# A change to a kernel

A Trainium2 kernel in raw Bass. Each change is traced through the code before it is run; then its result is given, and at the end why.

## The inputs

From the reference program:

~~~python
D_MODEL = 2048
BATCH = 1
SEQ = 256
DEPTH = 1
HEAD_DIM = 128
A_HEADS = 8
A_WIDTH = A_HEADS * HEAD_DIM
IDX_HEADS = 16
IDX_DIM = 64
TOPK_MAX = 256
B_HEADS = 4
B_WIDTH = B_HEADS * 2 * HEAD_DIM
Q_BLOCK = 128
ROPE_THETA = 10000.0
NORM_EPS = 1e-6
SUBLN_EPS = 1e-5
SPLIT_SIZES = (
    A_WIDTH, A_WIDTH, A_WIDTH, A_WIDTH,
    IDX_HEADS * IDX_DIM, IDX_DIM, IDX_HEADS,
    B_WIDTH, B_WIDTH, B_WIDTH, B_WIDTH,
    D_MODEL, D_MODEL,
)
IN_COLS = sum(SPLIT_SIZES)
kernel_name = 'hybrid_dsa_diffattn_gated_merge'
_drawn_inputs = setup_inputs
def setup_inputs(seed: int = 0) -> dict:
    key = jax.random.key(seed)
    ks = jax.random.split(key, 16)
    f32 = jnp.float32
    x = jax.random.normal(ks[0], (BATCH, SEQ, D_MODEL), f32)
    positions = jnp.broadcast_to(jnp.arange(SEQ, dtype=jnp.int32), (BATCH, SEQ))
    norm_gain = 1.0 + 0.02 * jax.random.normal(ks[1], (DEPTH, D_MODEL), f32)
    w_in = jax.random.normal(ks[2], (DEPTH, D_MODEL, IN_COLS), f32) * D_MODEL ** -0.5
    a_q_gain = 1.0 + 0.02 * jax.random.normal(ks[3], (DEPTH, HEAD_DIM), f32)
    a_k_gain = 1.0 + 0.02 * jax.random.normal(ks[4], (DEPTH, HEAD_DIM), f32)
    b_q_gain = 1.0 + 0.02 * jax.random.normal(ks[5], (DEPTH, HEAD_DIM), f32)
    b_k_gain = 1.0 + 0.02 * jax.random.normal(ks[6], (DEPTH, HEAD_DIM), f32)
    lambda_q1 = 0.1 * jax.random.normal(ks[7], (DEPTH, HEAD_DIM), f32)
    lambda_k1 = 0.1 * jax.random.normal(ks[8], (DEPTH, HEAD_DIM), f32)
    lambda_q2 = 0.1 * jax.random.normal(ks[9], (DEPTH, HEAD_DIM), f32)
    lambda_k2 = 0.1 * jax.random.normal(ks[10], (DEPTH, HEAD_DIM), f32)
    b_subln_gain = 1.0 + 0.02 * jax.random.normal(ks[11], (DEPTH, 2 * HEAD_DIM), f32)
    w_o_a = jax.random.normal(ks[12], (DEPTH, A_WIDTH, D_MODEL), f32) * A_WIDTH ** -0.5
    w_o_b = jax.random.normal(ks[13], (DEPTH, B_WIDTH, D_MODEL), f32) * B_WIDTH ** -0.5
    w_out = jax.random.normal(ks[14], (DEPTH, D_MODEL, D_MODEL), f32) * D_MODEL ** -0.5
    return {'x': x, 'positions': positions, 'norm_gain': norm_gain, 'w_in': w_in,
            'a_q_gain': a_q_gain, 'a_k_gain': a_k_gain, 'b_q_gain': b_q_gain, 'b_k_gain': b_k_gain,
            'lambda_q1': lambda_q1, 'lambda_k1': lambda_k1, 'lambda_q2': lambda_q2, 'lambda_k2': lambda_k2,
            'b_subln_gain': b_subln_gain, 'w_o_a': w_o_a, 'w_o_b': w_o_b, 'w_out': w_out}
def setup_inputs(seed=0):
    import zlib
    import numpy as np
    out = dict(_drawn_inputs(seed))
    spreads = {}
    factors = {'norm_gain': 4.18,
     'a_q_gain': 8.0,
     'a_k_gain': 8.0,
     'b_q_gain': 8.0,
     'b_k_gain': 8.0,
     'lambda_k1': 57.728,
     'lambda_q2': 7.039,
     'lambda_k2': 4.773,
     'b_subln_gain': 27.199,
     'lambda_q1': 8.0}
    for name, (base, spread) in spreads.items():
        noise = np.random.default_rng([zlib.crc32(name.encode()), seed]).standard_normal(out[name].shape)
        drawn = base * np.exp(spread * noise) if base else spread * noise
        out[name] = __import__('jax').numpy.asarray(drawn.astype(out[name].dtype))
    for name, factor in factors.items():
        out[name] = (out[name] * factor).astype(out[name].dtype)
    return out
~~~

## The kernel

This version passes the check below. Parts that the changes do not touch are left out, as marked.

~~~python
from contextlib import ExitStack
import concourse.bass as bass
from concourse import mybir
from concourse.alu_op_type import AluOpType as ALU
ACT = mybir.ActivationFunctionType
F32 = mybir.dt.float32
F32R = mybir.dt.float32r
I32 = mybir.dt.int32
P = 128
D = 2048
S = 256
LAST_PIECES = ((0, slice(0, 512)), (1, slice(0, 256)), (1, slice(256, 512)))
RT = S // P
KT = D // P
HD = 128
IDX_HEADS, IDX_DIM = 16, 64
TOPK = S // 4
A_HEADS, B_HEADS = 8, 4
NORM_EPS, SUBLN_EPS = 1e-6, 1e-5
LAMBDA_INIT = 0.2
SCALE = HD ** -0.5
IDX_SCALE = IDX_HEADS ** -0.5 * IDX_DIM ** -0.5
CW = 512
BLOCK = 32
# ... lines 25 to 31 stand in the diff
WARM_UP = 9
KIWI = IDX_DIM + IDX_HEADS
IDX_W = (384, 384, 256 + KIWI)
IDX_BLOCKS = tuple(w // P for w in IDX_W)
A_W = A_HEADS * HD
COL = {}
_at = 0
for _name, _width in (("qa", A_W), ("ka", A_W), ("va", A_W), ("ga", A_W), ("qi", A_W), ("kiwi", KIWI),
                      ("qb", A_W), ("kb", A_W), ("vb", A_W), ("gb", A_W), ("ma", D), ("mb", D)):
    COL[_name] = _at
    _at += _width
IN_COLS = _at
C_QK, C_V, C_G, C_M = 3, 11, 15, 19
# ... lines 45 to 50 left out
U_A = U_TOPK + CK
U_B = U_A + 4 * A_HEADS
# ... lines 53 to 63 left out
PACKED = 2
FIRST_UNITS = tuple((c, i) for i in range(CK) for c in range(PACKED))
FIRST_END = 2 * CK - 1
assert IDX_W[0] == IDX_W[1]
def chunk_end(c):
    return FIRST_END if isinstance(c, int) and c == 0 else c * CK + CK
# ... lines 70 to 77 stand in the diff
    at = (c - C_INDEX) % 2 * CK + i
    h = at - 1 if at <= 4 else at // 2 + 1 if at % 2 == 0 else None
    if at == 0 or h is None or h >= 8:
        return None
    return (c - C_INDEX) // 2 * 8 + h
def index_homes(c, h):
    h = h % 8
    wide = (chunk_bank(c + 1), chunk_bank(c + 1) + 1, 4, 5)[h // 4 * 2 + h % 2]
    return (6 + h % 2, h // 2 * P), (wide, h // 2 % 2 * S)
def chunk_bank(c):
    return 6 if c == PACKED else 2 * ((c + 1) % 2)
def build_layer(nc, x, x_columns, positions, w_in, a_q_gain, a_k_gain, b_q_gain, b_k_gain,
# ... lines 90 to 92 left out
    with ExitStack() as ctx:
        place = [-(-nc.sbuf_base // 64) * 64]
        def sb(name, shape, dt=F32, at=None):
            size = 4
            for n in shape[1:]:
                size *= n
            offset = place[0] if at is None else at
            if at is None:
                place[0] += -(-size // 64) * 64
                assert place[0] <= nc.sbuf_usable_end, (name, place[0])
            return nc.alloc_sbuf_tensor_at(name, shape, dt, offset=offset)
        def sem(name):
            return ctx.enter_context(nc.semaphore(name))
        raw = sb("raw", [P, RING, 2, CW])
        hi = sb("hi", [P, RING, 2, CW], F32R)
        lo = sb("lo", [P, RING, 2, CW], F32R)
        hT_hi = sb("hT_hi", [P, KT, S], F32R)
        hT_lo_flat = sb("hT_lo", [P, KT * LO_W + P // 2], F32R)
        hT_lo = hT_lo_flat[:, 0:KT * LO_W].rearrange("p (k n) -> p k n", n=LO_W)
        def lo_rows(k, r):
            return hT_lo[:, k, r * LO_STEP:r * LO_STEP + P]
        def packed_rows(k):
            return hT_lo[:, k, P // 2:P // 2 + P]
# ... lines 116 to 122 stand in the diff
        v_at = place[0]
        v = sb("v", [P, RT, 2 * A_W])
        v_r = sb("v_r", [P, RT, 2 * A_W], F32R, at=v_at)
        g_at = place[0]
        g = sb("g", [P, RT, 2 * A_W])
        g_r = sb("g_r", [P, RT, 2 * A_W], F32R, at=g_at)
        m_at = place[0]
        m = sb("m", [P, RT, 2 * D])
        m_r = sb("m_r", [P, RT, 2 * D], F32R, at=m_at)
        xt = sb("xt", [P, X_FRONT + KT * S], at=m_at)
        gainT, freq = xt[:, 0:KT], xt[:, KT:X_FRONT]
        K_LO, Q_LO, K_FIRST = slice(0, S), slice(S, S + P), slice(S + P, CW)
        K_LO_0, K_LO_1 = slice(0, P), slice(P, S)
        def of_map(t, part, home):
            return home[:, t % 2, t // 2 * CW + part.start:t // 2 * CW + part.stop]
        def of_four(n, part, home):
            maps = home[:, :, :].rearrange("p r (j s) -> p j r s", s=CW)
            first = {0: 0, 1: 0, 2: 4, 3: 4}[(n - C_QK) // 2] + 2 * ((n - C_QK) % 2)
            return maps[:, first:first + 2, :, part]
# ... lines 142 to 144 left out
        def x_tile(k):
            return xt[:, X_FRONT + k * S:X_FRONT + (k + 1) * S]
        vb_hi = qk_hi[:, 0:8, :].rearrange("p (r b) s -> p r (b s)", r=RT)
        vb_lo = v_r[:, :, A_W:2 * A_W]
        ident_r = sb("ident_r", [P, P], F32R)
        stage_at = place[0]
        stage = sb("stage", [P, RT, CW])
        stage_r = sb("stage_r", [P, RT, CW], F32R, at=stage_at)
        roped_at = place[0]
        roped = sb("roped", [P, RT, CW])
        roped_r = sb("roped_r", [P, RT, CW], F32R, at=roped_at)
        swapped_at = place[0]
        swapped = sb("swapped", [P, RT, CW])
        swapped_r = sb("swapped_r", [P, RT, CW], F32R, at=swapped_at)
        turned_home = nc.dram_tensor("turned", (P, RT * CW), F32, kind="Internal").ap()
        turned_rows = turned_home.rearrange("(q j) (c n) -> c j q n", j=BLOCK, c=P // BLOCK)
        def blocks_of(t):
            return t[:, :, :].rearrange("p r (b c i) -> p c (r b) i", c=P // BLOCK, i=BLOCK)
        landing = v[:, 0, A_W:2 * A_W]
        KEPT = 8 * 16
# ... lines 165 to 171 stand in the diff
        def by_three(t):
            return t.rearrange("p b (q i) -> p b q i", i=BLOCK)
        def columns_of(r):
            return landing.rearrange("p (q r a b i) -> p r a b q i", q=P // BLOCK, r=RT, a=2, i=BLOCK)[:, r]
# ... lines 176 to 179 left out
        def four_blocks(first):
            return qkT[:, first:first + 4, :].rearrange("p b s -> p (b s)")
# ... lines 182 to 189 left out
        QB_COLS = 3 * P
# ... lines 191 to 196 left out
        probsT = [work_flat[2][:, i * QB_COLS:(i + 1) * QB_COLS] for i in range(2)]
# ... lines 198 to 216 left out
        ss_x, ms_x, rstd = small[:, 0:2], small[:, 2:4], small[:, 4:6]
        ss_h, ms_h, r_h = small[:, 8:16], small[:, 16:24], small[:, 24:32]
        lam_s, lam_e, neg_lam = small[:, 32:34], small[:, 34:36], small[:, 36:37]
        max_s, neg_max, sum_p = small[:, 40:44], small[:, 44:48], small[:, 48:52]
        inv_p, mix = small[:, 52:56], small[:, 56:58]
# ... lines 222 to 237 left out
        tab_ci = g[:, 1, 0:128].rearrange("p (r d) -> p r d", r=RT)
        tab_si = g[:, 1, 128:256].rearrange("p (r d) -> p r d", r=RT)
        ps = ctx.enter_context(nc.psum_tensor("ps", [P, 8, CW], F32))
        T0, S0 = 4, 6
# ... lines 242 to 245 left out
        raw_landed = [sem(f"raw_landed_{i}") for i in range(RING)]
# ... lines 247 to 255 left out
        chunk_out, tail_out = sem("chunk_out"), sem("tail_out")
# ... lines 257 to 259 left out
        lam_sums, lam_exps = sem("lam_sums"), sem("lam_exps")
        x_squares, rstd_ready = sem("x_squares"), sem("rstd_ready")
        h_squares, r_h_ready, rope_done = sem("h_squares"), sem("r_h_ready"), sem("rope_done")
        qk_turned, turned_kept, turned_back = sem("qk_turned"), sem("turned_kept"), sem("turned_back")
        qkT_ready, qk_lo_ready = sem("qkT_ready"), sem("qk_lo_ready")
        index_turns, indexT_ready, index_lo_ready = sem("index_turns"), sem("indexT_ready"), sem("index_lo_ready")
        index_kept, index_back = ([sem(f"index_{what}_{n}") for n in range(C_QK)] for what in ("kept", "back"))
        idx_scores, idx_relu, idx_added = sem("idx_scores"), sem("idx_relu"), sem("idx_added")
        scores, neg_max_ready, probs_ready = sem("scores"), sem("neg_max_ready"), sem("probs_ready")
        probsT_psum, probsT_ready, heads_psum, og_ready = (sem("probsT_psum"), sem("probsT_ready"),
                                                           sem("heads_psum"), sem("og_ready"))
# ... lines 271 to 281 left out
        def _(sp):
            def load_x(j):
                at = slice(X_FRONT + X_CUTS[j] * S, X_FRONT + X_CUTS[j + 1] * S)
                sp.dma_start(xt[:, at], x_columns[:, at]).then_inc(x_landed[j], 16)
            def load_x_own(part):
                r, at = part // 2, slice((part % 2) * (D // 2), (part % 2 + 1) * (D // 2))
                sp.dma_start(x_own[:, r, at], x_rows[:, r, at]).then_inc(x_own_landed[r], 16)
# ... lines 289 to 294 left out
            def load(slot, u, weights, k0, col, width=CW):
                if not isinstance(u, int) or u >= RING:
                    sp.wait_ge(lo_ready, u - (RING - 1))
                src = weights[0][k0 * P:(k0 + 2) * P, bass.ds(col, width)].rearrange("(k p) n -> p k n", p=P)
                sp.dma_start(raw[:, slot, :, 0:width], src).then_inc(raw_landed[slot], 16)
            def load_chunk(c, col, width=CW):
                for i in range(CK):
                    load(i % RING, c * CK + i, w_in, 2 * i, col, width)
# ... lines 303 to 310 left out
            for u in range(EARLY, 2 * CK):
# ... lines 312 to 314 left out
                load(u % RING, u, w_in, 2 * i, COL["qi"] + c * IDX_W[0], IDX_W[0])
                if u == EARLY + 1:
                    sp.dma_start(pos_i[:, :], positions).then_inc(phases_landed, 16)
                if (c, i) in X_OWN_AFTER:
                    load_x_own(X_OWN_AFTER.index((c, i)))
# ... lines 320 to 322 left out
            for c, col in ((2, COL["qi"] + IDX_W[0] + IDX_W[1]),):
                for i in range(CK):
                    load(i % RING, c * CK + i, w_in, 2 * i, col, IDX_W[c])
                    if (c, i) in X_OWN_AFTER:
# ... lines 327 to 335 stand in the diff
            with sp.Fori(0, 8) as n:
                load_chunk(n + C_M, n * CW + COL["ma"])
            def load_projections(n):
                for b, weights in enumerate((w_o_a, w_o_b)):
                    for i in range(4):
                        load(i, n * 8 + (U_O + 4 * b + i), weights, 2 * i, n * CW)
            load_projections(0)
            sp.wait_ge(split_lo, 16)
            sp.dma_start(g[:, :, :], x_rows).then_inc(res_landed, 16)
            with sp.Fori(1, 4) as n:
                load_projections(n)
            with sp.Fori(0, 4) as n:
                for i in range(CK):
                    load(i % RING, n * CK + (U_W + i), w_out, 2 * i, n * CW)
            for n in range(3):
                sp.wait_ge(tail_out, 8 + n + 1)
                sp.dma_start(out_rows[:, :, n * CW:(n + 1) * CW],
                             g[:, :, n * CW:(n + 1) * CW]).then_inc(out_landed, 16)
            for n, (r, cols) in enumerate(LAST_PIECES):
# ... lines 355 to 357 left out
                sp.wait_ge(tail_out, 11 + n + 1)
                sp.dma_start(out_rows[:, r, at], g[:, r, at]).then_inc(out_landed, 16)
            sp.wait_ge(out_landed, (3 + len(LAST_PIECES)) * 16)
        @block.gpsimd
        def _(pool):
# ... lines 363 to 376 left out
            def mark(ins):
                ins.then_inc(pool_wrote, 1)
                wrote[0] = wrote[0] + 1
            def settle():
                pool.wait_ge(pool_wrote, wrote[0])
# ... lines 382 to 396 left out
            settle()
            for source, part, left in ((ang, TWO_PI_1, red2), (red2, TWO_PI_2, red3), (red3, TWO_PI_3, red4)):
                mark(ts(turns, red1, -part, None, ALU.mult))
                settle()
                mark(tt(left, turns, source, ALU.add))
                settle()
            mark(ts(ang, red4, PI_BELOW, -PI_BELOW, ALU.min, ALU.max))
            settle()
            mark(ts(turns, ang, 0.0, None, ALU.max))
            mark(ts(red1, ang, 0.0, None, ALU.min))
            settle()
            tt(absr, turns, red1, ALU.subtract).then_inc(reduced, 1)
            pool.wait_ge(sin_ready, 2)
            mark(ts(nsin_t, sin_t, -1.0, None, ALU.mult))
            settle()
            rows = [[t[:, r * 64:(r + 1) * 64] for t in (cos_t, nsin_t, sin_t)] for r in range(RT)]
            for r, (c_r, *s_r) in enumerate(rows):
                for b in range(2):
                    half_b = slice(b * 32, b * 32 + 32)
                    nc.gpsimd.tensor_copy(tab_ci[:, r, half_b], c_r[:, 0:64:2]).then_inc(index_tables_ready, 1)
# ... lines 417 to 422 stand in the diff
                    tt(tab_c[:, :, r, half_b], gains[:, :, half_b],
                       c_r.unsqueeze(1).to_broadcast(half_shape), ALU.mult).then_inc(tables_ready, 1)
                    tt(tab_s[:, :, r, half_b], gains[:, :, other],
                       s_r[b].unsqueeze(1).to_broadcast(half_shape), ALU.mult).then_inc(tables_ready, 1)
            ts(sub_gain[:, :], sub_gain[:, :], 1.0 - LAMBDA_INIT, None, ALU.mult).then_inc(tables_ready, 1)
            pool.wait_ge(x_squares, RT)
            root(rstd, ms_x, ss_x, D, RT, NORM_EPS).then_inc(rstd_ready, 1)
            def keep_index(t):
                pool.wait_ge(index_turns, t + 1)
                pool.dma_start(index_home[t], index_turned[t]).then_inc(index_kept[t], 16)
            keep_index(0)
            keep_index(1)
# ... lines 435 to 443 stand in the diff
                        to = index_landing[t][c * BLOCK:(c + 1) * BLOCK, :]
                        pool.dma_start(to.rearrange("j (q n) -> j q n", q=P // BLOCK), index_rows[c]
                                       ).then_inc(index_back[t], 16)
                pool.wait_ge(qk_turned, n + 1)
                pool.dma_start(turned_home, swapped[:, :, :].rearrange("p r n -> p (r n)")).then_inc(turned_kept, 16)
                pool.wait_ge(turned_kept, 16 * n + 16)
                if n == 0:
                    pool.wait_ge(lam_sums, 1)
                else:
                    pool.wait_ge(qk_lo_ready, n)
                for c in range(P // BLOCK):
                    to = landing[c * BLOCK:(c + 1) * BLOCK, :]
                    pool.dma_start(to.rearrange("j (q n) -> j q n", q=P // BLOCK), turned_rows[c]).then_inc(turned_back, 16)
# ... lines 457 to 465 left out
            for h in range(B_HEADS):
# ... lines 467 to 472 left out
                root(r_o, ms_o, ss_o, 2 * HD, RT, SUBLN_EPS).then_inc(r_o_ready, 1)
# ... lines 474 to 480 left out
            for n in range(3):
                pool.wait_ge(merged_turned, n + 1)
                pool.wait_ge(turned_back, 64 * n + 4 * KEPT)
# ... lines 484 to 487 left out
                for c in range(P // BLOCK):
                    to = roped[c * BLOCK:(c + 1) * BLOCK, :, :].rearrange("j r n -> j (r n)")
                    pool.dma_start(to.rearrange("j (q n) -> j q n", q=P // BLOCK), turned_rows[c]).then_inc(turned_back, 16)
        @block.tensor
        def _(pe):
# ... lines 493 to 527 left out
            def w_in_unit(c, i, bank, width=CW):
                if not isinstance(c, int) or c >= 2:
                    if i == 0 and not (isinstance(c, int) and c == PACKED):
                        pe.wait_ge(chunk_out, c - 1)
# ... lines 532 to 553 left out
            def index_scores(c):
                eight = INDEX_CHUNKS.index(c)
                if eight == 0:
                    pe.wait_ge(indexT_ready, C_QK)
                    pe.wait_ge(index_lo_ready, C_QK)
                else:
                    pe.wait_ge(idx_relu, 8)
                pe.wait_ge(chunk_out, c)
# ... lines 562 to 585 left out
            def weighted_values(pT, bank, col, width):
                o = ps[:, bank, :]
                mm(o[:, 0:width], pT[:, 0:P], v[:, 0, col:col + width], start=True, stop=True)
                mm(o[:, width:2 * width], pT[:, P:2 * P], v[:, 0, col:col + width], start=True, stop=False)
                mm(o[:, width:2 * width], pT[:, 2 * P:3 * P], v[:, 1, col:col + width],
                   start=False, stop=True).then_inc(heads_psum, 1)
            def split_values(hi_T, col):
# ... lines 593 to 600 left out
                ins.then_inc(heads_psum, 1)
            for c in range(C_V, C_O):
                for i in range(CK):
# ... lines 604 to 606 left out
                    if c - 1 in INDEX_CHUNKS and i == 0:
                        pe.wait_ge(idx_relu, 8 * INDEX_CHUNKS.index(c - 1) + 4)
                    if U_A <= u < U_B:
                        h, step = divmod(u - U_A, 4)
                        if step == 0:
                            if h < 2:
                                pe.wait_ge(idx_relu, IDX_HEADS)
                                pe.wait_ge(ident_ready, 1)
                                pe.wait_ge(qkT_ready, 8)
# ... lines 616 to 626 stand in the diff
                        h, step = divmod(u - U_B, 8)
                        if step == 0:
                            pe.wait_ge(og_ready, A_HEADS + h)
                            for n in range(2):
                                qk_scores(A_HEADS + 2 * h + n, QB + 2 * h + n, KB + 2 * h + n, S0 + n)
                        if step == 4:
                            pe.wait_ge(mixed, h + 1)
                            transpose_probs(probs_r[0], h)
                        if step == 5:
# ... lines 636 to 638 left out
                            split_values(pT_hi[h % 2], 2 * h * HD)
# ... lines 640 to 644 left out
            def projections(n):
                for branch in range(2):
                    for i in range(4):
                        first = isinstance(n, int)
                        if i == 0 and first:
                            pe.wait_ge(chunk_out, C_O - 1 + branch)
                            pe.wait_ge(split_lo, 8 + 4 * (branch + 1))
                        if i == 0 and not first:
                            pe.wait_ge(tail_out, n * 2 + (branch - 1))
# ... lines 654 to 699 left out
        def _(act):
# ... lines 701 to 721 left out
            def gated_hi(a, r):
                if a == 0 and r == 0:
                    act.wait_ge(heads_psum, A_HEADS + B_HEADS)
# ... lines 725 to 728 left out
            def make_hi(u, slot, turn, width=CW):
                act.wait_ge(raw_landed[slot], turn * 16 + 16)
                if not isinstance(u, int) or u >= RING:
                    act.wait_ge(unit_done, u - (RING - 1))
# ... lines 733 to 736 left out
            def chunk_to(c, dst, func=ACT.Copy, bank=None, width=CW):
# ... lines 738 to 744 left out
                if isinstance(c, int) and c == C_QK - 1:
                    for r in range(RT):
                        ins = activation(kst[:, r, :], ps[:, bank + r, width:width + KIWI], func)
                ins.then_inc(chunk_out, 1)
            def index_chunk(n):
                if n > 0:
                    act.wait_ge(rope_done, n)
                width = IDX_BLOCKS[n] * P
                chunk_to(n, lambda r: stage[:, r, 0:width], width=width)
            def qk_chunk(n, bank):
                act.wait_ge(rope_done, n)
                chunk_to(n, lambda r: stage[:, r, :], bank=bank)
                act.wait_ge(chunk_out, n + 1)
                if n > C_QK:
                    act.wait_ge(turned_kept, 16 * (n - C_QK))
                for r in range(RT):
                    for h in range(4):
                        at = slice(h * HD, (h + 1) * HD)
                        j = 4 * r + h
                        ins = activation(swapped[:, r, at], stage[:, r, at], ACT.Square,
                                         accum_out=ss_h[:, j:j + 1])
                ins.then_inc(h_squares, 1)
            def qkT_out(n):
                act.wait_ge(turned_back, 64 * (n - C_QK) + 64)
                if (n - C_QK) // 2 % 2 == 0:
                    activation(by_blocks(of_blocks(n, slice(P, S), qk_hi)), columns_of(1), ACT.Copy)
                    activation(by_blocks(of_blocks(n, slice(0, P), qkT)), columns_of(0),
                               ACT.Copy).then_inc(qkT_ready, 1)
                else:
                    for r in range(RT):
                        activation(by_blocks(of_blocks(n, slice(r * P, (r + 1) * P), qk_hi)), columns_of(r), ACT.Copy)
                    activation(by_blocks(of_four(n, K_FIRST, m)), columns_of(0), ACT.Copy).then_inc(qkT_ready, 1)
            def index_T_out(n):
                act.wait_ge(index_back[n], 64)
                first, blocks = QI + sum(IDX_BLOCKS[:n]), IDX_BLOCKS[n]
                activation(by_three(qk_hi[:, first:first + blocks, P:S]), index_columns(n, 1)[:, 0:blocks], ACT.Copy)
                ins = activation(by_three(qkT[:, first:first + blocks, 0:P]), index_columns(n, 0)[:, 0:blocks], ACT.Copy)
# ... lines 782 to 794 left out
            for u in range(1, FIRST_END):
# ... lines 796 to 800 left out
                else:
                    make_hi(u, u % RING, u // RING, IDX_W[0])
            for c in range(1, C_QK + 2):
                for i in range(FIRST_END - RING - CK if c == 1 else 0, CK):
                    if (c, i) == (1, 4):
# ... lines 806 to 831 stand in the diff
                act.wait_ge(neg_max_ready, tile + 1)
                for t, at in enumerate((slice(0, P), slice(P, QB_COLS))):
                    j = 2 * n + t
                    ins = activation(probs[buf][:, at], masked[buf][:, at], ACT.Exp, scale=SCALE,
                                     bias=neg_max[:, j:j + 1], accum_out=sum_p[:, j:j + 1])
                ins.then_inc(probs_ready, 1)
            def probsT_out(head, buf):
                act.wait_ge(probsT_psum, head + 1)
                activation(probsT[buf] if head < A_HEADS else pT_hi[buf], ps[:, T0 + buf, 0:QB_COLS], ACT.Copy).then_inc(probsT_ready, 1)
            for c in range(C_V, C_O):
                for i in range(CK):
                    u = c * CK + i
                    if i == 0:
                        if c == C_V:
                            qk_chunk(c - 1, chunk_bank(c - 1))
                        elif c <= C_G:
                            at = (c - 1 - C_V) * CW
                            chunk_to(c - 1, lambda r: v[:, r, at:at + CW])
                        elif c <= C_M:
                            at = (c - 1 - C_G) * CW
# ... lines 852 to 868 left out
                    if c == U_TOPK // CK and i in (2, 4):
                        at = slice((i - 2) // 2 * CW, i // 2 * CW)
                        act.wait_ge(chunk_out, C_G)
                        activation(vb_hi[:, :, at], v[:, :, A_W:2 * A_W][:, :, at], ACT.Copy).then_inc(vb_hi_ready, 1)
                    if U_A <= u < U_B:
                        h, step = divmod(u - U_A, 4)
# ... lines 875 to 878 left out
                    if U_B <= u < U_OGT:
                        h, step = divmod(u - U_B, 8)
# ... lines 881 to 888 left out
                        if step == 5:
                            act.wait_ge(heads_psum, A_HEADS + h + 1)
# ... lines 891 to 894 left out
                    if u >= U_OGT and i % 2 == 0:
                        n = (u - U_OGT) // 2
                        gated_hi(n // 2, n % 2)
                        if n >= 1 and n <= 6:
                            act.wait_ge(chunk_out, C_M + n)
                            part = m[:, :, (n - 1) * CW:n * CW]
                            activation(part, part, ACT.Sigmoid).then_inc(gates_ready, 1)
                    make_hi_ahead(c, i)
            def merged_hi(n):
                act.wait_ge(turned_back, 64 * n + 4 * KEPT + 64)
# ... lines 905 to 923 left out
        def _(dve):
            tt, stt, ts = nc.vector.tensor_tensor, nc.vector.scalar_tensor_tensor, nc.vector.tensor_scalar
            wrote = [0]
            def mark(ins):
                ins.then_inc(dve_wrote, 1)
                wrote[0] = wrote[0] + 1
            def settle():
                dve.wait_ge(dve_wrote, wrote[0])
# ... lines 932 to 950 left out
            def rope_products(n, width, cos_of, sin_of, rows, cols=CW):
                heads, hw = cols // width, width // 2
                src, cos_out, sin_out = (t[:, :, 0:cols].rearrange("p r (h d) -> p r h d", d=width)
                                         for t in (stage, roped, swapped))
                if 0 in rows and 0 < n < C_QK:
                    dve.wait_ge(index_turns, n)
                if 0 in rows and n > C_QK:
                    dve.wait_ge(turned_kept, 16 * (n - C_QK))
                for r in rows:
                    c_tab = cos_of(r).unsqueeze(1).to_broadcast([P, heads, width])
                    mark(tt(cos_out[:, r], src[:, r], c_tab, ALU.mult))
                    for b in range(2):
                        half_b, other = slice(b * hw, (b + 1) * hw), slice((1 - b) * hw, (2 - b) * hw)
                        s_tab = sin_of(r)[:, half_b].unsqueeze(1).to_broadcast([P, heads, hw])
                        mark(tt(sin_out[:, r, :, half_b], src[:, r, :, other], s_tab, ALU.mult))
            def rope_sum(cols=CW):
                settle()
                tt(roped[:, :, 0:cols], roped[:, :, 0:cols], swapped[:, :, 0:cols], ALU.add).then_inc(rope_done, 1)
            def norm_rope(n, i_tab, step):
                if step == 0:
                    if isinstance(n, int) and n == C_QK:
                        dve.wait_ge(tables_ready, 4 * RT + 1)
                    dve.wait_ge(r_h_ready, n - (C_QK - 1))
                    src = stage[:, :, :].rearrange("p r (h d) -> p (r h) d", d=HD)
                    mark(tt(src, src, r_h.unsqueeze(2).to_broadcast([P, 8, HD]), ALU.mult))
                elif step == 1:
                    settle()
                    rope_products(n, HD, lambda r: tab_c[:, bass.ds(i_tab, 1), r, :].squeeze(1),
                                  lambda r: tab_s[:, bass.ds(i_tab, 1), r, :].squeeze(1), range(RT))
                else:
                    rope_sum()
            def index_rope(n, step):
                if step == 0:
                    dve.wait_ge(index_tables_ready, 4 * RT)
                    dve.wait_ge(chunk_out, n + 1)
                    if n < PACKED:
# ... lines 987 to 993 stand in the diff
            def turned_by_row_tile(n):
                return index_turned[n].rearrange("p (c r b i) -> p r c b i", c=P // BLOCK, r=RT, i=BLOCK)
            def index_turn(n):
                dve.wait_ge(rope_done, n + 1)
# ... lines 998 to 1004 left out
                else:
                    mark(ins)
            def index_key():
                dve.wait_ge(rstd_ready, 1)
                mark(stt(rstd_2, rstd, IDX_SCALE, rstd, ALU.mult, ALU.mult))
                for r in range(RT):
                    own = rstd[:, r:r + 1]
                    mark(stt(k_cos[:, r], kst[:, r, 0:IDX_DIM], own, tab_ci[:, r], ALU.mult, ALU.mult))
                    for b in range(2):
                        half_b, other = slice(b * 32, b * 32 + 32), slice(32 - b * 32, 64 - b * 32)
                        mark(stt(k_swap[:, r, half_b], kst[:, r, other], own, tab_si[:, r, half_b], ALU.mult, ALU.mult))
                settle()
                for r in range(RT):
                    mark(ts(w_idx[:, r, :], kst[:, r, IDX_DIM:KIWI], rstd_2[:, r:r + 1], None, ALU.mult))
                for b in range(2):
                    mark(tt(kr[:, :, b * IDX_DIM:(b + 1) * IDX_DIM], k_cos, k_swap, ALU.add))
                settle()
                for r in range(RT):
                    src = kr[:, r, :].rearrange("p (c i) -> p c i", i=BLOCK)
                    ins = nc.vector.transpose(turned_by_row_tile(C_QK - 1)[:, r, :, IDX_BLOCKS[-1]], src)
                ins.then_inc(index_turns, 1)
            def index_lo_out(n):
# ... lines 1027 to 1034 left out
                ins.then_inc(index_lo_ready, 1)
            def turn(n):
                dve.wait_ge(rope_done, n + 1)
# ... lines 1038 to 1045 left out
            ts(hT_hi[:, 0, :], x_tile(0), gainT[:, 0:1], None, ALU.mult).then_inc(x_hi_first, 1)
# ... lines 1047 to 1054 left out
            for u in range(1, FIRST_END):
                if FIRST_UNITS[u][0] == 0:
                    x_lo(FIRST_UNITS[u][1])
                make_lo(u, u % RING, IDX_W[0])
            for c in range(1, C_QK + 2):
                for i in range(FIRST_END - RING - CK if c == 1 else 0, CK):
                    if c == 4 and i == 4:
                        dve.wait_ge(consts_landed, 9 * 16)
                        mark(tt(lam_prod[:, 0], lams[:, 0], lams[:, 1], ALU.mult))
                        mark(tt(lam_prod[:, 1], lams[:, 2], lams[:, 3], ALU.mult))
# ... lines 1065 to 1079 stand in the diff
                for i in range(CK):
                    if 1 <= i <= 3:
# ... lines 1082 to 1090 stand in the diff
                dve.wait_ge(scores, tile + 1)
                for t, at in enumerate((slice(0, P), slice(P, QB_COLS))):
                    j = 2 * n + t
                    mark(nc.vector.tensor_tensor_reduce(
                        out=masked[buf][:, at], in0=ps[:, bank, at], in1=bias[:, at], scale=1.0, scalar=MARK,
                        op0=ALU.add, op1=ALU.max, accum_out=max_s[:, j:j + 1]))
                settle()
                ts(neg_max[:, 2 * n:2 * n + 2], max_s[:, 2 * n:2 * n + 2], -SCALE, None,
                   ALU.mult).then_inc(neg_max_ready, 1)
            def turn_gated(a):
                dve.wait_ge(og_ready, (8, 8, 10, 12)[a])
                for r in range(RT):
                    src = g[:, r, a * CW:(a + 1) * CW].rearrange("p (b c i) -> p c b i", c=P // BLOCK, i=BLOCK)
                    to = gated_turned[a].rearrange("p (c r n) -> p r c n", c=P // BLOCK, r=RT)[:, r]
                    ins = nc.vector.transpose(to.rearrange("p c (b i) -> p c b i", i=BLOCK), src)
                ins.then_inc(gated_turns, 1)
            def gated_lo(a, r):
# ... lines 1108 to 1113 stand in the diff
                for t, at in enumerate(tiles):
                    mark(nc.vector.max(top8[:, t], score[:, at]))
                settle()
                for t, at in enumerate(tiles):
                    mark(nc.vector.match_replace(score[:, at], top8[:, t], score[:, at], MARK))
            for c in range(C_V, C_O):
                for i in range(CK):
                    u = c * CK + i
                    if c == C_V and 1 <= i <= 3:
                        norm_rope(c - 1, 3, i - 1)
# ... lines 1124 to 1128 left out
                    if h is not None:
# ... lines 1130 to 1132 left out
                        settle()
                        for t, at in enumerate((slice(0, P), slice(P, QB_COLS))):
                            ins = stt(score[:, at], rel[h % 4][:, at], w_idx[:, t, h:h + 1],
                                      (bias_b if h == 0 else score)[:, at], ALU.mult, ALU.add)
                            if t == 0:
                                mark(ins)
# ... lines 1139 to 1142 left out
                    if u == U_A - 1:
                        settle()
                        mark(ts(bias_a[:, :], score[:, :], 0.5 * MARK, NEG, ALU.is_gt, ALU.mult))
                        settle()
                        mark(tt(bias_a[:, :], bias_a[:, :], bias_b[:, :], ALU.add))
                        settle()
                    if U_A <= u < U_B:
                        h, step = divmod(u - U_A, 4)
# ... lines 1151 to 1172 stand in the diff
                            dve.wait_ge(chunk_out, C_M)
                        part = g[:, r, A_W:2 * A_W].rearrange("p (h d) -> p h d", d=2 * HD)
                        mark(tt(part, part, sub_gain[:, :].unsqueeze(1).to_broadcast([P, B_HEADS, 2 * HD]), ALU.mult))
                    if U_B <= u < U_OGT:
                        h, step = divmod(u - U_B, 8)
                        if step == 0:
                            for n in range(2):
                                masked_max(n, S0 + n, bias_b, n, A_HEADS + 2 * h + n)
                        if step == 2:
                            dve.wait_ge(probs_ready, A_HEADS + 2 * h + 2)
                            mark(nc.vector.reciprocal(inv_p, sum_p))
                            if h == 0:
                                dve.wait_ge(lam_exps, 1)
                                mark(stt(neg_lam, lam_e[:, 1:2], -LAMBDA_INIT, lam_e[:, 0:1],
                                         ALU.add, ALU.subtract))
                            settle()
                            mark(stt(mix, sum_p[:, 0:2], neg_lam, inv_p[:, 2:4], ALU.mult, ALU.mult))
                            settle()
                            for t, at in enumerate((slice(0, P), slice(P, QB_COLS))):
                                ins = stt(probs[0][:, at], probs[1][:, at], mix[:, t:t + 1], probs[0][:, at],
                                          ALU.mult, ALU.add)
                            ins.then_inc(mixed, 1)
                        if step == 3:
                            dve.wait_ge(probsT_ready, A_HEADS + h + 1)
                            tt(pT_lo[:, :], ps[:, T0 + h % 2, 0:QB_COLS], pT_hi[h % 2].bitcast(F32),
                               ALU.subtract).then_inc(pT_lo_ready, 1)
                        if step == 6:
# ... lines 1200 to 1202 left out
                            for t in range(RT):
                                at = A_W + h * 2 * HD
                                part = g[:, t, at:at + 2 * HD]
                                ins = stt(part, ps[:, S0, t * 2 * HD:(t + 1) * 2 * HD], f_o[:, t:t + 1], part,
                                          ALU.mult, ALU.mult)
                            ins.then_inc(og_ready, 1)
# ... lines 1209 to 1214 left out
            def add_residual(u, n):
# ... lines 1216 to 1218 left out
                part = g[:, :, n * CW:(n + 1) * CW]
                bank = 2 * (n % 2)
                tt(part, ps[:, bank:bank + 2, :], part, ALU.add).then_inc(tail_out, 1)
            def gate_a(n):
                dve.wait_ge(unit_done, n * 8 + (U_O + 4))
                part = m[:, :, bass.ds(n * CW, CW)]
                tt(part, ps[:, 0:2, :], part, ALU.mult).then_inc(tail_out, 1)
            def gate_b_and_merge(n):
                dve.wait_ge(unit_done, n * 8 + (U_O + 8))
                a_part, b_part = (m[:, :, bass.ds(n * CW + b * D, CW)] for b in range(2))
                tt(b_part, ps[:, 2:4, :], b_part, ALU.mult).then_inc(tail_out, 1)
# ... lines 1230 to 1251 left out
            for n in range(8):
                for i in range(8):
# ... lines 1254 to 1262 left out
                    if n < 4 and i == 4:
                        if n == 0:
                            dve.wait_ge(gates_ready, 6)
                            dve.wait_ge(chunk_out, C_O)
# ... lines 1267 to 1271 left out
            for n, (r, cols) in enumerate(LAST_PIECES):
                if n == 1:
                    dve.wait_ge(unit_done, U_END - 1)
                    part = g[:, 1, 3 * CW:4 * CW]
                    tt(part, ps[:, 3, :], part, ALU.add).then_inc(rest_added, 1)
                    dve.wait_ge(rest_added, 1)
                dve.wait_ge(last_pieces, n + 1)
                part = g[:, r, 3 * CW + cols.start:3 * CW + cols.stop]
                tt(part, ps[:, 2 + r if n == 0 else S0 + n - 1, cols], part, ALU.add).then_inc(tail_out, 1)
# ... lines 1281 to 1304 left out
~~~

## The check

Each version is built for the chip and then run in the instruction-level simulator with its race detector on. The run must end, and the outputs must be finite and agree with the reference within bounds. A version can fail by a data race, a semaphore race, a deadlock, NaN or inf, wrong values, a read of memory that it has not written, or a refusal by the build. The simulator fills memory that was never written with NaN and refuses most reads of bytes that still belong to an earlier tile. The race detector takes semaphore waits and drains, with what follows from them, as order. Queue order serves between TensorE's matmuls and transposes, except in the row-tile case below; on another engine it does not order a compute instruction's write after an earlier compute instruction's read, whatever the distance. It also counts as data races, when nothing orders them, two engines on one PSUM bank and 32-partition quadrant, reads included; two matmuls from different row tiles of one tiling mode into one bank and quadrant; and two Pool instructions in which different Q7 cores both read or both write the same 16 partitions, the cores being counted from each operand's start partition. A wait on an engine's compute instruction covers its earlier compute instructions. Most reads of SBUF or PSUM bytes last written under another tensor's name are refused, padding included.

## Change 1, to the kernel above

~~~diff
--- before.py
+++ after.py
@@ -25,7 +25,7 @@
 X_CUTS = (0, 1, 2, 4, 6, 8, 10, 12, 14, 16)
 X_FRONT = KT + HD // 2
 EARLY = 3
-X_OWN_AFTER = ((2, 1), (2, 3), (2, 5), (2, 7))
+X_OWN_AFTER = ((2, 4), (3, 0), (3, 3), (3, 6))
 LO_STEP, LO_W = P + P // 2, P + P // 2 + P
 CK = 8
 RING = 4
@@ -70,8 +70,11 @@
 def chunk_width(c):
     return IDX_W[c] if c < C_QK else CW
 INDEX_CHUNKS = (C_INDEX, C_INDEX + 2)
-INDEX_OUT = ((1, 7), (2, 3), (3, 0))
-INDEX_ROPE = (2 * CK, 2 * CK + 4, 3 * CK + 1)
+INDEX_OUT = ((1, 7), (2, 4), (3, 3))
+INDEX_ROPE = (2 * CK, 3 * CK, 3 * CK + 4)
+X_SQUARES = ((3, 5), (4, 1))
+FIRST_LATER = 3
+LATE = {C_QK: 3, C_QK + 1: 1}
 def index_head(c, i):
     if not C_INDEX <= c < C_INDEX + 4:
         return None
@@ -116,7 +119,7 @@
         qk_at = place[0]
         qkT = sb("qkT", [P, 5 * 8, S])
         qk_hi = sb("qk_hi", [P, 5 * 8, S], F32R, at=qk_at)
-        x_own = sb("x_own", [P, RT, D], at=qk_at + 4 * 24 * S)
+        x_own = sb("x_own", [P, RT, D], at=qk_at)
         ogT_hi = sb("ogT_hi", [P, KT, S], F32R, at=qk_at)
         ogT_lo = sb("ogT_lo", [P, KT, S], F32R, at=qk_at + 4 * KT * S)
         QI, QA, KA, QB, KB = 0, 8, 16, 24, 32
@@ -165,7 +168,7 @@
         index_home = nc.dram_tensor("index", (C_QK, P, RT * 3 * P), F32, kind="Internal").ap()
         def three_blocks(first):
             return qkT[:, first:first + 3, :].rearrange("p b s -> p (b s)")
-        index_turned = [three_blocks(at) for at in (16, 19, 12)]
+        index_turned = [three_blocks(at) for at in (16, 19, 24)]
         index_landing = [three_blocks(at) for at in (32, 35, 27)]
         def index_columns(n, r):
             return index_landing[n].rearrange("p (q r b i) -> p r b q i", q=P // BLOCK, r=RT, i=BLOCK)[:, r]
@@ -327,9 +330,14 @@
                         load_x_own(X_OWN_AFTER.index((c, i)))
                     for to, row in rows[i:i + 1] if c == 2 and i < CK - 1 else rows[i:] if c == 2 else ():
                         sp.dma_start(to, row[0].partition_broadcast(P)).then_inc(consts_landed, 16)
-            with sp.Fori(0, 2) as branch:
-                with sp.Fori(0, 4) as n:
-                    load_chunk(C_QK + branch * 4 + n, branch * COL["qb"] + n * CW)
+            for i in range(CK):
+                load(i % RING, C_QK * CK + i, w_in, 2 * i, 0)
+                if (C_QK, i) in X_OWN_AFTER:
+                    load_x_own(X_OWN_AFTER.index((C_QK, i)))
+            with sp.Fori(1, 4) as n:
+                load_chunk(n + C_QK, n * CW)
+            with sp.Fori(0, 4) as n:
+                load_chunk(n + (C_QK + 4), n * CW + COL["qb"])
             for c, name in ((C_V, "va"), (C_V + 2, "vb"), (C_G, "ga"), (C_G + 2, "gb")):
                 with sp.Fori(0, 2) as n:
                     load_chunk(n + c, n * CW + COL[name])
@@ -417,6 +425,7 @@
                     nc.gpsimd.tensor_copy(tab_si[:, r, half_b], s_r[b][:, 0:64:2]).then_inc(index_tables_ready, 1)
             half_shape = [P, 4, HD // 2]
             pool.wait_ge(consts_landed, 9 * 16)
+            pool.wait_ge(rope_done, PACKED)
             for r, (c_r, *s_r) in enumerate(rows):
                 for b in range(2):
                     half_b, other = slice(b * 64, b * 64 + 64), slice(64 - b * 64, 128 - b * 64)
@@ -435,9 +444,10 @@
             for n in range(8):
                 pool.wait_ge(h_squares, n + 1)
                 root(r_h, ms_h, ss_h, HD, 8, NORM_EPS).then_inc(r_h_ready, 1)
-                if n == 1:
+                if n == 2:
                     keep_index(2)
-                for t in range(C_QK if n == 1 else 0):
+                if 1 <= n <= C_QK:
+                    t = n - 1
                     pool.wait_ge(index_kept[t], 16)
                     index_rows = index_home[t].rearrange("(q j) (c n) -> c j q n", j=BLOCK, c=P // BLOCK)
                     for c in range(P // BLOCK):
@@ -616,11 +626,14 @@
                                 pe.wait_ge(qk_lo_ready, 8)
                             else:
                                 pe.wait_ge(og_ready, h - 1)
+                            if h > 0:
+                                pe.wait_ge(probsT_ready, h)
+                                weighted_values(probsT[(h - 1) % 2], S0 + (h - 1) % 2, (h - 1) * HD, HD)
                             qk_scores(h, QA + h, KA + h, S0 + h % 2)
                         if step == 2:
                             pe.wait_ge(probs_ready, h + 1)
                             transpose_probs(probs_r[h % 2], h)
-                        if step == 3:
+                        if step == 3 and h == A_HEADS - 1:
                             pe.wait_ge(probsT_ready, h + 1)
                             weighted_values(probsT[h % 2], S0 + h % 2, h * HD, HD)
                     if U_B <= u < U_OGT:
@@ -806,26 +819,24 @@
                         act.wait_ge(reduced, 1)
                         activation(sin_t, ang, ACT.Sin).then_inc(sin_ready, 1)
                         activation(cos_t, absr, ACT.Sin, scale=-1.0, bias=HALF_PI).then_inc(sin_ready, 1)
-                    if c == C_QK and i in (1, 4):
-                        r = i // 4
+                    if (c, i) in X_SQUARES:
+                        r = X_SQUARES.index((c, i))
                         act.wait_ge(x_own_landed[r], 2 * 16)
-                        act.wait_ge(x_squares, r)
-                        junk = qkT[:, 0:8, :].rearrange("p a b -> p (a b)")
-                        activation(junk, x_own[:, r, :], ACT.Square, accum_out=ss_x[:, r:r + 1]).then_inc(x_squares, 1)
+                        activation(x_own[:, r, :], x_own[:, r, :], ACT.Square,
+                                   accum_out=ss_x[:, r:r + 1]).then_inc(x_squares, 1)
                     if (c, i) in INDEX_OUT:
                         index_chunk(INDEX_OUT.index((c, i)))
-                    if (c, i) == (C_QK + 1, 0):
+                    if (c, i) == (C_QK + 1, FIRST_LATER):
                         act.wait_ge(rstd_ready, 1)
-                    if c > C_QK and i == 0:
                         qk_chunk(c - 1, chunk_bank(c - 1))
                     make_hi_ahead(c, i)
             for c in range(C_QK + 2, C_V):
                 for i in range(CK):
                     if i == 0:
                         qk_chunk(c - 1, chunk_bank(c - 1))
-                    if i == 2:
+                    if i == 2 + LATE.get(c - 2, 0):
                         qkT_out(c - 2)
-                    if c == C_QK + 3 and 3 <= i <= 5:
+                    if c == C_QK + 5 and 3 <= i <= 5:
                         index_T_out(i - 3)
                     make_hi_ahead(c, i)
             def exps(tile, buf, n):
@@ -987,7 +998,8 @@
                         upper = stage[P // 2:P, 0, 0:IDX_BLOCKS[n] * P]
                         mark(tt(upper, upper, swapped[P // 2:P, 0, 0:IDX_BLOCKS[n] * P], ALU.add))
                         settle()
-                    rope_products(n, IDX_DIM, lambda r: tab_ci[:, r, :], lambda r: tab_si[:, r, :], range(RT),
+                if step < RT:
+                    rope_products(n, IDX_DIM, lambda r: tab_ci[:, r, :], lambda r: tab_si[:, r, :], (step,),
                                   IDX_BLOCKS[n] * P)
                 else:
                     rope_sum(IDX_BLOCKS[n] * P)
@@ -1065,15 +1077,13 @@
                         settle()
                         nc.vector.reduce_sum(lam_s, lam_prod, axis=mybir.AxisListType.X).then_inc(lam_sums, 1)
                     for n, at in enumerate(INDEX_ROPE):
-                        if c * CK + i - at in (0, 1):
+                        if c * CK + i - at in (0, 1, 2):
                             index_rope(n, c * CK + i - at)
-                        if c * CK + i - at == 2:
+                        if c * CK + i - at == 3:
                             index_turn(n)
-                    if (c, i) == (C_QK + 1, 6):
-                        index_key()
-                    if c == C_QK + 1 and 1 <= i <= 3:
-                        norm_rope(c - 1, 0, i - 1)
-                    if c == C_QK + 1 and i == 3:
+                    if c == C_QK + 1 and 1 <= i - FIRST_LATER <= 3:
+                        norm_rope(c - 1, 0, i - FIRST_LATER - 1)
+                    if c == C_QK + 1 and i == FIRST_LATER + 3:
                         turn(c - 1)
                     make_lo_ahead(c, i)
             for c in range(C_QK + 2, C_V):
@@ -1082,9 +1092,11 @@
                         norm_rope(c - 1, (c - 1 - C_QK) // 2, i - 1)
                     if i == 3:
                         turn(c - 1)
-                    if i == 4:
+                    if i == 4 + LATE.get(c - 2, 0):
                         qk_lo_out(c - 2)
-                    if c == C_QK + 3 and i >= 5:
+                    if (c, i) == (C_QK + 2, 5):
+                        index_key()
+                    if c == C_QK + 5 and i >= 5:
                         index_lo_out(i - 5)
                     make_lo_ahead(c, i)
             def masked_max(buf, bank, bias, n, tile):
@@ -1108,6 +1120,18 @@
                 dve.wait_ge(split_hi, 9 + 2 * a + r)
                 tt(k_tiles(ogT_lo, a, r), gated_columns(a, r), k_tiles(ogT_hi, a, r).bitcast(F32),
                    ALU.subtract).then_inc(split_lo, 1)
+            def gate_head(h):
+                n = h % 2
+                dve.wait_ge(probs_ready, h + 1)
+                mark(nc.vector.reciprocal(inv_p[:, 2 * n:2 * n + 2], sum_p[:, 2 * n:2 * n + 2]))
+                dve.wait_ge(heads_psum, h + 1)
+                dve.wait_ge(chunk_out, C_G + 2)
+                settle()
+                for t in range(RT):
+                    part = g[:, t, h * HD:(h + 1) * HD]
+                    ins = stt(part, ps[:, S0 + n, t * HD:(t + 1) * HD], inv_p[:, 2 * n + t:2 * n + t + 1],
+                              part, ALU.mult, ALU.mult)
+                ins.then_inc(og_ready, 1)
             def topk_round():
                 tiles = (slice(0, P), slice(P, QB_COLS))
                 settle()
@@ -1151,22 +1175,15 @@
                         n = h % 2
                         if step == 0:
                             masked_max(n, S0 + n, bias_a, n, h)
+                            if h > 0:
+                                gate_head(h - 1)
                         if step == 1 and h < 2:
                             at = slice(h * CW, (h + 1) * CW)
                             dve.wait_ge(vb_hi_ready, h + 1)
                             tt(vb_lo[:, :, at], v[:, :, A_W:2 * A_W][:, :, at], vb_hi[:, :, at].bitcast(F32),
                                ALU.subtract).then_inc(vb_lo_ready, 1)
-                        if step == 3:
-                            dve.wait_ge(probs_ready, h + 1)
-                            mark(nc.vector.reciprocal(inv_p[:, 2 * n:2 * n + 2], sum_p[:, 2 * n:2 * n + 2]))
-                            dve.wait_ge(heads_psum, h + 1)
-                            dve.wait_ge(chunk_out, C_G + 2)
-                            settle()
-                            for t in range(RT):
-                                part = g[:, t, h * HD:(h + 1) * HD]
-                                ins = stt(part, ps[:, S0 + n, t * HD:(t + 1) * HD], inv_p[:, 2 * n + t:2 * n + t + 1],
-                                          part, ALU.mult, ALU.mult)
-                            ins.then_inc(og_ready, 1)
+                        if step == 3 and h == A_HEADS - 1:
+                            gate_head(h)
                     if c == C_M and i in (1, 2):
                         r = i - 1
                         if r == 0:
~~~

### Trace

1. The diff, in order.
   - `X_OWN_AFTER` moves the `x_own` loads to (2,4), (3,0), (3,3), (3,6).
   - `INDEX_OUT` and `INDEX_ROPE` move; `X_SQUARES`, `FIRST_LATER` and `LATE` are new.
   - `x_own` moves to `qk_at`: 16 KiB, blocks 0..15 of `qkT`/`qk_hi` at 1 KiB each.
   - `index_turned[2]` moves from block 12 to 24 (24..26).
   - SP peels chunk 3 out of its loop.
   - Pool waits `rope_done` 2 before the tables. `keep_index(2)` goes to n=2 and the index returns go to n=1..3.
   - PE delays weighted values by one head (banks 6 and 7).
   - ACT squares `x_own` in place, runs `qk_chunk(3)` at (4,3), `qkT_out(3)` at (5,5), `qkT_out(4)` at (6,3), and `index_T_out` at (8,3..5).
   - DVE splits `index_rope` by row, runs `index_key` at (5,5), `index_lo_out` at (8,5..7), and adds `gate_head`.

2. `x_own` loads. Part = index: parts 0 and 1 feed row 0, parts 2 and 3 feed row 1. Parts 1..3 come from the peeled loop, since `C_QK` is 3. ACT at (3,5) waits `x_own_landed[0]` 32, and at (4,1) `x_own_landed[1]` 32. The in-place square touches one row each time, so the lost `x_squares` wait, which ordered the shared `junk`, has nothing left to order. Blocks 8..11 are next written by `qkT_out(3)`, which waits `turned_back` 64. That descends from `h_squares` 1, which ACT issues after both squares. Ordered.

3. SP columns. Chunk 3 uses column 0, n=1..3 use 512..1536, which completes `qa` and `ka`; then four chunks from `COL["qb"]` cover `qb` and `kb`. Eight chunks as before.

4. Index rope. Step 0 covers row 0, step 1 row 1, step 2 the sum, step 3 the turn. `n=0` runs at u=16..19, `n=1` at 24..27, `n=2` at 28..31. ACT's chunk 1 at (2,4) waits `rope_done` 1 from u=18; chunk 2 at (3,3) waits 2 from u=26. `rope_products` waits `index_turns` with row 0, which also covers row 1 later in the queue. `rope_sum` settles over the marks of both rows. No overlap remains.

5. Could the late `qk_chunk(3)` at u=35 hang? It needs `rstd_ready`. Pool needs `rope_done` 2 (u=26), the constants and `x_squares` 2 (ACT u=33). PE's chunk 5 starts at unit 40 and needs `chunk_out` 4. The first call `make_hi_ahead(1,3)`, at u=11, must follow unit 14, so the lead is four units. ACT has therefore made hi up to 38, which needs only unit 34 done. DVE's `norm_rope(3)` at u=36..38 gets `r_h_ready` 1 from that `h_squares`. No cycle.

6. `index_key` at (5,5) gives `index_turns` 3; Pool waits for it at n=2, after `h_squares` 3 from ACT (6,0). Nothing DVE needs before (5,5) lies behind it. `index_kept[0..2]` are awaited at n=1, 2, 3. Blocks 16..21 are overwritten only by `qkT_out(5)` and later, behind `turned_back` 192, after kept 0 and 1. The homes of `kst` and `k_cos` are left out.

7. Index landing, delayed by two chunks. `index_landing = [three_blocks(at) for at in (32, 35, 27)]`, so landing 2 is blocks 27..29. Its readers are `index_T_out(2)` on ACT at (8,5) and `index_lo_out(2)` on DVE at (8,7). The body of the latter is left out, but a lo part is the unrounded value minus hi, as in the printed `gated_lo`, and the unrounded value for the split rows lies in the landing. The next writer is `qkT_out(7)` on ACT at (9,2), as `i == 2 + LATE.get(7, 0)`. Chunk 7 is the first `qb` chunk; with `QB` = 24 and four heads it fills blocks 24..27. The `of_blocks` body is left out, but PE reads `QB + 2 * h + n`, so the first four heads belong there. Landing columns are `(q r b i)` with 192 columns per q; block 27 holds all of q=0 and part of q=1, so every row tile has columns in it. Block 27 is shared.

8. Does anything order DVE (8,7) before ACT (9,2)?
   - `act.wait_ge(turned_back, 64 * (n - C_QK) + 64)` is 320, Pool's n=4. Pool there waits `h_squares` 5 from ACT (8,0), `qk_turned` 5 from `turn(7)` at DVE (8,3), and `qk_lo_ready` 4 from `qk_lo_out(6)` at DVE (8,4). All precede (8,7).
   - `qk_chunk(8)` at (9,0) waits `rope_done` 8: three index sums plus chunks 3..7, the last at DVE (8,3). Its `turned_kept` 80 is Pool's n=4 again.
   - `make_hi_ahead(9,1)` makes unit 77 and waits `unit_done` 74, so unit 73 is finished. Its lo is made by `make_lo_ahead` at u=69, DVE (8,5). SP's load of unit 77 waits `lo_ready` 74, the same event.
   - `index_lo_ready` is awaited by PE in `index_scores` only, in the later chunks.

   The latest DVE point known to ACT is (8,5), two units before the read. In the old version the read was at (6,7), and ACT's `turned_back` 320 covered it through `qk_lo_ready` 4 at DVE (8,4). The Trainium skill's architecture page says engines run in parallel and meet only through semaphores, so ACT's write and DVE's read of block 27 stay unordered.

9. Gated heads. `weighted_values(h-1)` at step 0 of h writes bank 6+(h-1)%2, whose scores DVE has read before `probs_ready` h. `qk_scores(h)` reuses the bank of h-2 after `og_ready` h-1, given by `gate_head(h-2)` at step 0 of h-1. `sum_p` of slot n is rewritten by `exps(h)` only after `neg_max_ready` h+1, later in DVE's queue than `gate_head(h-2)`. `probsT[(h-1)%2]` is rewritten for h+1 after PE's transpose of h+1, behind the weighted values. The last head runs at step 3, giving `og_ready` 8. These close.

10. Weighing. No hang, column error or unwritten read follows from the printed lines. The unordered pair on block 27 stands on the printed waits, and a happens-before detector meets it regardless of timing. The left-out bodies of `index_lo_out` and `of_blocks` carry the remaining doubt. The forecast is a data race between DVE's late index read and ACT's write of the first `qb` heads.

Verdict before the run: it fails with a data race (chance of passing: 22 in 100).

### Result

The version failed with a data race.

~~~text
RaceCondition: Single-core race (core 0)
WRITE(turned) without proper synchronization with prior op READ(turned) that updates turned_back to 16, but this WRITE only waited on turned_back >= 0. Both are SDMA packets (numbered per (queue, engine) ring, over the whole run, in the order their producers registered them): prior is packets on SWDGE queue 0 (qPoolDynamic) engines 0,1,2,3,4,5,6,7,8,9,10,11,12,13,14,15 (#3 on engine 0); current is packets on SWDGE queue 0 (qPoolDynamic) engines 0,1,2,3,4,5,6,7,8,9,10,11,12,13,14,15 (#11 on engine 0): the two DMAs spray these bytes over their engines differently (or the simulator does not know  [cut]
Prior Instruction I-939 :  PL DMACopy wait:S[lam_sums]>=1 out=[dt.float32@v_59_set+1024:[[4096, 32], [256, 4], [1, 256]]] in=[dt.float32@turned_set:[[1024, 32], [32768, 4], [1, 256]]] queue=qPoolDynamic mode=Copy oob_is_err=True cce_op=AluOpType.bypass single_packet=False ant_dge_precooked=False  update:S[turned_back]+=16
Current Instruction I-953 :  PL DMACopy wait:S[qk_turned]>=2 out=[dt.float32@turned_set:[[1024, 128], [1, 1024]]] in=[dt.float32@swapped_71_set:[[1024, 128], [1, 1024]]] queue=qPoolDynamic mode=Copy oob_is_err=True cce_op=AluOpType.bypass single_packet=False ant_dge_precooked=False  update:S[turned_kept]+=16
~~~

## Why change 1 failed

Another version passed the same check. Against the failing version:

~~~diff
--- before.py
+++ after.py
@@ -455,6 +455,8 @@
                         pool.dma_start(to.rearrange("j (q n) -> j q n", q=P // BLOCK), index_rows[c]
                                        ).then_inc(index_back[t], 16)
                 pool.wait_ge(qk_turned, n + 1)
+                if n > 0:
+                    pool.wait_ge(turned_back, 64 * n)
                 pool.dma_start(turned_home, swapped[:, :, :].rearrange("p r n -> p (r n)")).then_inc(turned_kept, 16)
                 pool.wait_ge(turned_kept, 16 * n + 16)
                 if n == 0:
@@ -779,6 +781,8 @@
                 ins.then_inc(h_squares, 1)
             def qkT_out(n):
                 act.wait_ge(turned_back, 64 * (n - C_QK) + 64)
+                if n == C_QK + 4:
+                    act.wait_ge(index_lo_ready, C_QK)
                 if (n - C_QK) // 2 % 2 == 0:
                     activation(by_blocks(of_blocks(n, slice(P, S), qk_hi)), columns_of(1), ACT.Copy)
                     activation(by_blocks(of_blocks(n, slice(0, P), qkT)), columns_of(0),
~~~

On Pool, trip n=0 issues four reads of `turned_rows[c]`, each adding 16 to `turned_back`. At n=1 the write of `turned_home` itself waits only for `qk_turned` 2, and the trip's earlier waits, `h_squares` 2 and `index_kept[0]`, do not follow from those reads. The message pairs the first read (I-939) with that write (I-953).

`LATE` removed the link. Previously ACT ran `qkT_out(3)`, with its `turned_back` 64, at (5,2) before `make_hi_ahead`. DVE's lo for that unit needs this hi (body left out, so likely), and `turn(4)` came next at (5,3). Now `qkT_out(3)` is at (5,5). A second cover also left: `keep_index(2)` at n=1 was issued behind the reads and its `index_kept[2]` awaited before the write. By the DMA page's strongly ordered increments, that implied their data had landed. Now, of the index copies, n=1 awaits only `index_kept[0]`, issued before the reads.

By the same lines n=2 is likely open too: `qkT_out(4)` and `turn(5)` both stand at (6,3) (not run).

`pool.wait_ge(turned_back, 64 * n)` cures it: 64 and 128 are every read issued so far. A chip may be harmed: the DMA page says nothing orders DMAs across the 16 engines and gives the completion semaphore as the order. The message says that the two may spray these bytes differently, so ring order does not serve.

The trace in hindsight. The trace reached the outcome by another cause: step 8 rests on block 27, where DVE's late `index_lo_out(2)` meets ACT's `qkT_out(7)`. The reported pair is two DMAs on `turned`, met earlier. Step 6 followed Pool's moved `keep_index(2)` and index waits, but did not ask what orders the next write of `turned_home` after the reads.



Block 27 stays likely, not shown by this run: steps 7 and 8 used the left-out bodies of `index_lo_out` and `of_blocks`. The passing version does not have it; `act.wait_ge(index_lo_ready, C_QK)` at `n == C_QK + 4` puts all three lo parts before that write.

To carry over. When a change delays a consumer that waits for a DMA's completion, or moves a wait on a later DMA, check each reused DRAM scratch: which remaining wait covers the full count of its reads before the next write.
